# A change to a kernel

A Trainium2 kernel in Tile. Each change is traced through the code before it is run; then its result is given, and at the end why.

## The inputs

From the reference program:

~~~python
D_MODEL = 1024
BATCH = 1
SEQ = 2048
DEPTH = 1
HEAD_DIM = 64
N_HEADS_A = 8
N_KV_A = 2
N_HEADS_B = 8
N_KV_B = 2
WIDTH_A = N_HEADS_A * HEAD_DIM
WIDTH_B = N_HEADS_B * HEAD_DIM
MIX_WIDTH = WIDTH_A + WIDTH_B
Q_BLOCK = 128
WINDOW = 128
GRID_W = 64
ROPE_THETA = 10000.0
EPS = 1e-6
D_FF = ((8 * D_MODEL + 3 * 256 - 1) // (3 * 256)) * 256
IN_COLS = (N_HEADS_A + 2 * N_KV_A + N_HEADS_B + 2 * N_KV_B) * HEAD_DIM
SPLITS = tuple(int(s) for s in np.cumsum([WIDTH_A, N_KV_A * HEAD_DIM, N_KV_A * HEAD_DIM,
                                           WIDTH_B, N_KV_B * HEAD_DIM])[:])
kernel_name = "hybrid_axial_global_windowed_sink_gqa_encoder"
_drawn_inputs = setup_inputs
def setup_inputs(seed: int = 0) -> dict:
    key = jax.random.key(seed)
    ks = jax.random.split(key, 16)
    f32 = jnp.float32
    def gain(k, n):
        return 1.0 + 0.05 * jax.random.normal(k, (DEPTH, n), f32)
    def dense(k, fan_in, fan_out):
        return jax.random.normal(k, (DEPTH, fan_in, fan_out), f32) * fan_in ** -0.5
    return {
        "x": jax.random.normal(ks[0], (BATCH, SEQ, D_MODEL), f32),
        "norm_mix_pre": gain(ks[1], D_MODEL),
        "w_in": dense(ks[2], D_MODEL, IN_COLS),
        "q_norm_a": gain(ks[3], HEAD_DIM),
        "k_norm_a": gain(ks[4], HEAD_DIM),
        "sink_b": 0.5 * jax.random.normal(ks[5], (DEPTH, N_HEADS_B), f32),
        "group_norm_a": gain(ks[6], WIDTH_A),
        "group_norm_b": gain(ks[7], WIDTH_B),
        "w_out": dense(ks[8], MIX_WIDTH, D_MODEL),
        "norm_mix_post": gain(ks[9], D_MODEL),
        "norm_ffn_pre": gain(ks[10], D_MODEL),
        "w_gate": dense(ks[11], D_MODEL, D_FF),
        "w_up": dense(ks[12], D_MODEL, D_FF),
        "w_down": dense(ks[13], D_FF, D_MODEL),
        "norm_ffn_post": gain(ks[14], D_MODEL),
    }
def setup_inputs(seed=0):
    import zlib
    import numpy as np
    out = dict(_drawn_inputs(seed))
    spreads = {}
    factors = {'sink_b': 8.0}
    for name, (base, spread) in spreads.items():
        noise = np.random.default_rng([zlib.crc32(name.encode()), seed]).standard_normal(out[name].shape)
        drawn = base * np.exp(spread * noise) if base else spread * noise
        out[name] = __import__('jax').numpy.asarray(drawn.astype(out[name].dtype))
    for name, factor in factors.items():
        out[name] = (out[name] * factor).astype(out[name].dtype)
    return out
~~~

## The kernel

This version passes the check below. Parts that the changes do not touch are left out, as marked.

~~~python
from contextlib import ExitStack
import numpy as np
import concourse.bass as bass
import concourse.tile as tile
from concourse import mybir
from concourse.masks import make_identity
from concourse._compat import with_exitstack
F32 = mybir.dt.float32
F32R = mybir.dt.float32r
AF = mybir.ActivationFunctionType
ALU = mybir.AluOpType
AX = mybir.AxisListType
PSUM = bass.MemoryType.PSUM
DRAM = bass.MemoryType.DRAM
P = 128
S = 2048
D = 1024
NT = S // P
NK = D // P
HD = 64
DFF = 2816
NFF = DFF // P
CH = 512
NCH = S // CH
TPC = CH // P
EPS = 1e-6
SAFE_SCORE = 40.0
AHEAD = 3
LATE = 2
HP = 0
GAP = 400
# ... lines 32 to 37 stand in the diff
    return ap.bitcast(F32R)
ROWS = (slice(0, HD), slice(HD, P))
def mix(*streams):
    live = [[0.0, total, gen] for total, gen in streams]
    while live:
        s = min(live, key=lambda e: e[0] / e[1])
        try:
            s[0] += next(s[2])
        except StopIteration:
            live.remove(s)
def chain(*gens):
    for g in gens:
        yield from g
class Layer:
    def __init__(self, ctx, tc, ins, out):
# ... lines 53 to 55 left out
        nc = self.nc
        dram = ctx.enter_context(tc.tile_pool(name="dram", bufs=1, space=DRAM))
        def scratch(name, shape, n):
            return [dram.tile(shape, F32, name=f"{name}{i}") for i in range(n)]
        self.QA = scratch("QA", [P, 2, 512], NT)
        self.K1D = scratch("K1D", [4, P, 2, P], NT // 4)
        self.K2D = scratch("K2D", [4, HD + 1, 2, P], NT // 4)
        self.VD = scratch("VD", [4, P, 2, 192], NT // 4)
        self.OB = scratch("OB", [P, 512], NT)
# ... lines 65 to 70 stand in the diff
        make_identity(nc, self.ident)
        self.z1 = cp.tile([P, P], F32R, name="z1")
        nc.vector.memset(f32(self.z1)[:, 0:HD], 0.0)
        nc.vector.memset(f32(self.z1)[:, HD:P], 1.0)
        self.ones2 = cp.tile([P, 2], F32, name="ones2")
        nc.vector.memset(self.ones2, 1.0)
        self.mhalf = cp.tile([P, 16], F32, name="mhalf")
        nc.vector.memset(self.mhalf, -0.5)
        self.sink_b = cp.tile([P, 8], F32, name="sink_b")
        self.sink_c = cp.tile([8, 1], F32, name="sink_c")
# ... lines 81 to 86 stand in the diff
        p = c.enter_context(self.tc.tile_pool(name=name, bufs=bufs, side=side, reuse_waits="tile", **kw))
        return p, c.close
    def load(self, dst, src):
        self.nc.sync.dma_start(out=dst, in_=src)
    def bcast_row(self, dst, src):
        self.load(dst, src.partition_broadcast(P))
    def rsqrt(self, out, ssq, n, w):
        nc = self.nc
        ms = self.sm.tile([P, 16], F32, tag="ms", name="ms")
        nc.vector.tensor_scalar(ms[:, :w], ssq, 1.0 / n, EPS, op0=ALU.mult, op1=ALU.add)
        nc.gpsimd.tensor_tensor(out, ms[:, :w], self.mhalf[:, :w], op=ALU.pow)
    def bank(self, pool, tag, bufs=1):
        return pool.tile([P, 512], F32, tag=tag, bufs=bufs, name=tag)
    def mm_bank(self):
        return self.bank(self.ps, "mm", 3)
    def run(self):
        nc, tc = self.nc, self.tc
        self.ps, close_ps = self.pool("ps", psum=True)
        self.bp, close_b = self.pool("bp", 2)
        ps_p, close_pp = self.pool("ps_p", psum=True, side="right")
        self.ps_p = ps_p
        self.wp, close_w = self.pool("wp", 2, side="right")
        self.load(self.gpre, self.i["norm_mix_pre"].rearrange("(k p) -> p k", p=P))
# ... lines 110 to 115 left out
        self.load_w_in(2, NK)
        for g in (self.prep(0), self.prep(1)):
            for _ in g:
                pass
        mix((2 * 15552, self.proj((0, 1))), (24000, self.wait(20000, self.prep(2))))
        for t in range(2, NT):
# ... lines 122 to 128 left out
            b += [self.prep(t + 1)] if t + 1 < NT else []
            b += [self.bmax(t - 2)]
            mix((15552, self.proj((t,))), (10500, chain(*b)))
        for _ in chain(self.battn(NT - 3), self.heads(NT - 1)):
            pass
        close_w()
        close_pp()
        self.ap, close_a = self.pool("ap", 2, side="right")
        self.ps_a, close_pa = self.pool("ps_a", psum=True, side="right")
        self.load_kv()
        reg = nc.values_load(self.flag[0:1, 0:1], min_val=0, max_val=1)
        with tc.If(reg > 0):
            self.shifts()
        self.load_shift(0)
        tail = chain(self.bmax(NT - 2), self.battn(NT - 2), self.bmax(NT - 1), self.battn(NT - 1))
        self.stream = self.attn()
        self.unit = 0
        mix((18000, tail), (36000, self.take(32 + LAG)))
# ... lines 147 to 167 stand in the diff
    def small_consts(self):
        nc = self.nc
        gains = self.sm.tile([1, 2, HD], F32, tag="gains", bufs=1, name="gains")
        big = self.sm.tile([1, 4], F32, tag="big", bufs=1, name="big")
        for j, nm in enumerate(("q_norm_a", "k_norm_a")):
            self.load(gains[:, j], self.i[nm].rearrange("(o d) -> o d", o=1))
        nc.vector.tensor_tensor(gains, gains, gains, op=ALU.mult)
        nc.vector.tensor_reduce(big[:, 0:2], gains, axis=AX.X, op=ALU.max)
# ... lines 176 to 181 stand in the diff
            for h in range(2):
                self.load(self.gg[ROWS[h], 4 * j:4 * j + 4],
                          self.i[nm][256 * h:256 * h + 256].rearrange("(p d) -> d p", d=HD))
    def b_consts(self):
        nc, bp = self.nc, self.bp
        self.G = self.wp.tile([P, 2, 2, HD], F32, tag="G", bufs=1, name="G")
        for j, nm in enumerate(("q_norm_a", "k_norm_a")):
            self.bcast_row(self.G[:, j, 0, :], self.i[nm])
            self.bcast_row(self.G[:, j, 1, 0:32], self.i[nm][32:64])
            self.bcast_row(self.G[:, j, 1, 32:64], self.i[nm][0:32])
        nc.vector.tensor_scalar(self.G[:, 0], self.G[:, 0], 0.125, None, op0=ALU.mult)
        self.band = bp.tile([P, 3 * P], F32, tag="band", bufs=1, name="band")
        nc.gpsimd.memset(self.band, 0.0)
        for cs, sg in ((slice(0, P), 1), (slice(2 * P, 3 * P), -1)):
            nc.gpsimd.affine_select(out=self.band[:, cs], in_=self.band[:, cs], pattern=[[sg, P]],
# ... lines 197 to 199 left out
        for t in range(NT):
            self.load(self.SH[t], zero)
# ... lines 202 to 214 left out
    def load_w_in(self, k0, k1):
        nc, wp = self.nc, self.wp
        w_in = self.i["w_in"].rearrange("(k p) n -> p k n", p=P)
        if k0 == 0:
            self.w_hi = wp.tile([P, NK, 1536], F32R, tag="w_hi", bufs=1, name="w_hi")
            self.w_lo = wp.tile([P, NK, 1536], F32R, tag="w_lo", bufs=1, name="w_lo")
        for k in range(k0, k1):
            for n in range(3):
                raw = self.bp.tile([P, 512], F32, tag=("pf", "ph", "pl")[n], bufs=2, name="wraw")
                if n < 2:
                    self.load(raw, w_in[:, k, 768 * n:768 * n + 512])
                    outs = [[w[:, k, n * 512:(n + 1) * 512].rearrange("p (q g d) -> p g q d", g=2, d=HD)[:, g]
                             for g in range(2)] for w in (self.w_hi, self.w_lo)]
                    srcs = [raw[:, g * 256:(g + 1) * 256].rearrange("p (q d) -> p q d", d=HD) for g in range(2)]
                else:
                    self.load(raw.rearrange("p (a c) -> p a c", a=2),
                              w_in[:, k].rearrange("p (a c) -> p a c", a=2)[:, :, 512:768])
                    outs = [[w[:, k, 1024:1536]] for w in (self.w_hi, self.w_lo)]
                    srcs = [raw]
                for src, hi, lo in zip(srcs, *outs):
                    nc.scalar.activation(hi, src, AF.Copy, scale=self.gpre[:, k:k + 1])
                    nc.vector.scalar_tensor_tensor(lo, src, self.gpre[:, k:k + 1], f32(hi),
                                                   op0=ALU.mult, op1=ALU.subtract)
    def load_x(self, t):
        if t < NT and t not in self.xts:
            x_t = self.wp.tile([P, D], F32, tag="x", name="x_t")
            self.load(x_t, self.i["x"][t * P:(t + 1) * P, :])
            self.xts[t] = x_t
    def prep(self, t):
        nc, wp, sm = self.nc, self.wp, self.sm
        self.load_x(t)
        x_t = self.xts[t]
        tab = wp.tile([P, 4, HD], F32, tag="tab", name="tab")
        self.load(tab, self.i["rope"][t * P:(t + 1) * P])
        hl = []
        for h in range(2):
            tp = self.bank(self.ps, "oo", 2) if t == 2 else self.mm_bank()
            for k in range(4):
                nc.tensor.transpose(out=tp[:, k * P:(k + 1) * P],
                                    in_=x_t[:, (h * 4 + k) * P:(h * 4 + k + 1) * P], identity=self.ident)
            xh = wp.tile([P, 4, P], F32R, tag="xh", bufs=4, name="xh")
            xl = wp.tile([P, 4, P], F32R, tag="xl", bufs=4, name="xl")
            tpv = tp.rearrange("p (k c) -> p k c", k=4)
            nc.scalar.activation(xh, tpv, AF.Copy)
            nc.vector.tensor_tensor(xl, tpv, f32(xh), op=ALU.subtract)
            hl.append((xh, xl))
            yield 436
        ssq = sm.tile([P, 1], F32, tag="ssq", name="ssq")
        nc.scalar.activation(x_t, x_t, AF.Square, accum_out=ssq)
        rstd = sm.tile([P, 2], F32, tag="rstd", name="rstd")
        self.rsqrt(rstd[:, 0:1], ssq, D, 1)
        nc.vector.tensor_scalar(rstd[:, 1:2], rstd[:, 0:1], 0.125, None, op0=ALU.mult)
        TA = wp.tile([P, 2, 2, HD], F32, tag="TA", bufs=1, name="TA")
        nc.gpsimd.tensor_tensor(TA, tab[:, 0:2].unsqueeze(1).broadcast_to([P, 2, 2, HD]), self.G, op=ALU.mult)
# ... lines 269 to 288 left out
    def evac(self, t, pq):
# ... lines 290 to 298 left out
        for j, hi, lo in ((0, va[:, :, HD:P], va[:, :, 0:HD]), (1, vb[:, :, 0, 0:HD], vb[:, :, 1, 0:HD])):
            src = kv[:, j, P:2 * P].rearrange("p (g d) -> p g d", g=2)
# ... lines 301 to 308 left out
    def rope(self, t):
        nc, wp, sm = self.nc, self.wp, self.sm
        hl, rstd, tab, TA = self.pre.pop(t)
# ... lines 312 to 314 left out
        sq = wp.tile([P, 640], F32, tag="rs", bufs=1, name="sq")
# ... lines 316 to 320 left out
        nc.vector.tensor_tensor(a3, a3, f.unsqueeze(2).broadcast_to([P, 10, HD]), op=ALU.mult)
        res = []
        for grp in (1, 0):
            src = nat[:, grp, :].rearrange("p (h d) -> p h d", d=HD)
# ... lines 325 to 342 left out
    def heads(self, t):
# ... lines 344 to 348 left out
        for j, src in ((1, rb), (0, ra)):
            nc.tensor.transpose(out=tk[:, j, :], in_=src[:, 8:10, :].rearrange("p h d -> p (h d)"),
                                identity=self.ident)
# ... lines 352 to 371 left out
        for src, R in ((rb, RB), (ra, RA)):
            tp = self.mm_bank()
# ... lines 374 to 385 left out
    def bmax(self, t):
        nc, bp, sm = self.nc, self.bp, self.sm
# ... lines 388 to 392 left out
        lo = 1 if t == 0 else 0
        hi = 2 if t == NT - 1 else 3
# ... lines 395 to 398 left out
        for h in range(8):
# ... lines 400 to 403 left out
            nc.vector.tensor_tensor_reduce(out=sc[:, 0:n], in0=sc[:, 0:n], in1=self.band[:, lo * P:hi * P],
                                           op0=ALU.add, op1=ALU.max, scale=1.0, scalar=-3.0e38,
                                           accum_out=mx[:, h:h + 1])
            yield 163
        nc.vector.tensor_tensor(mx, mx, self.sink_b, op=ALU.max)
        tp = self.mm_bank()
# ... lines 410 to 423 left out
    def battn(self, t):
# ... lines 425 to 431 left out
        for u in range(len(units) + 2):
# ... lines 433 to 450 left out
            if u >= 2:
# ... lines 452 to 456 left out
                V = self.VB[kb % self.NR]
# ... lines 458 to 470 left out
    def load_kv(self):
# ... lines 472 to 474 left out
        self.V = ap.tile([P, NT, 2, 192], F32R, tag="V", bufs=1, name="V")
        self.qt, self.fin = {}, {}
        self.nxy, self.ns = 0, 0
        for q in range(NT // 4):
            ts = slice(4 * q, 4 * q + 4)
# ... lines 480 to 484 left out
    def shifts(self):
        nc, ap, sm = self.nc, self.ap, self.sm
        for t in range(NT):
# ... lines 488 to 500 left out
            tp = self.mm_bank()
# ... lines 502 to 528 left out
        for _ in range(2):
# ... lines 530 to 532 left out
    def take(self, stop):
        while self.unit < stop:
            try:
                with self.tc.high_priority(offset=HP):
                    c = next(self.stream)
            except StopIteration:
                return
            yield c
    def normalize(self, o, den, j):
        cs = slice(j * P, (j + 1) * P)
        self.nc.vector.reciprocal(den[:, cs], den[:, cs])
        self.nc.vector.tensor_tensor(o[:, cs], o[:, cs], den[:, cs], op=ALU.mult)
    def attn(self):
        nc, ap = self.nc, self.ap
        units = [(t, g, kt) for t in range(NT) for g in range(2) for kt in range(NT)]
        pend, acc, XY, out, later, norm = {}, {}, {}, {}, {}, {}
        for u in range(len(units) + AHEAD + LATE + 6):
            self.unit = u
            if u < len(units):
# ... lines 552 to 565 left out
                else:
                    nc.scalar.activation(ph, sc, AF.Copy)
                nc.vector.tensor_tensor(pl, sc, f32(ph), op=ALU.subtract)
                if kt in POOL_KT:
                    a = acc.get((t, g))
                    if a is None:
                        acc[t, g] = ph
                    elif a.dtype == F32R:
                        acc[t, g] = ap.tile([P, 512], F32, tag="acc", name="acc")
                        nc.gpsimd.tensor_tensor(acc[t, g], f32(a), f32(ph), op=ALU.add)
                    else:
                        nc.gpsimd.tensor_tensor(a, a, f32(ph), op=ALU.add)
                pend[u] = ph, pl
                yield 432
            if 0 <= u - AHEAD < len(units):
                t, g, kt = units[u - AHEAD]
                ph, pl = pend.pop(u - AHEAD)
                f, l = kt == 0, kt == NT - 1
                if f:
                    XY[t, g] = self.xy_banks(t)
                X, Y = XY[t, g]
                nc.tensor.matmul(X, lhsT=self.V[:, kt, g, 0:P], rhs=ph, start=f, stop=l)
                nc.tensor.matmul(Y, lhsT=self.V[:, kt, g, HD:192], rhs=pl, start=f, stop=False)
                if kt not in POOL_KT:
                    nc.tensor.matmul(Y, lhsT=self.z1, rhs=ph, start=False, stop=False)
                if l:
                    if g == 0:
                        out[t] = (ap.tile([P, 512], F32, tag="oa", bufs=2, name="oa"),
                                  ap.tile([P, 512], F32, tag="dena", bufs=1, name="dena"))
                    oa = out[t][0]
                    nc.scalar.activation(oa[ROWS[g]], X[HD:P], AF.Copy)
                    nc.vector.tensor_tensor(oa[ROWS[g]], X[0:HD], oa[ROWS[g]], op=ALU.add)
                    later[u + LATE] = t, g
                yield 432
            if u in later:
                t, g = later.pop(u)
                oa, den = out[t]
                X, Y = XY.pop((t, g))
                a = acc.pop((t, g))
                ah = ap.tile([P, 512], F32R, tag="aha", bufs=1, name="aha")
                al = ap.tile([P, 512], F32R, tag="ala", bufs=1, name="ala")
                nc.scalar.activation(ah, a, AF.Copy)
                nc.vector.tensor_tensor(al, a, f32(ah), op=ALU.subtract)
                nc.tensor.matmul(Y, lhsT=self.z1, rhs=ah, start=False, stop=False)
                nc.tensor.matmul(Y, lhsT=self.z1, rhs=al, start=False, stop=True)
                nc.scalar.activation(den[ROWS[g]], Y[HD:P], AF.Copy)
                nc.vector.tensor_tensor(oa[ROWS[g]], Y[0:HD], oa[ROWS[g]], op=ALU.add)
                if g == 1:
                    norm[u + 1] = t, oa, den, 0
                yield 432
            if u in norm:
                t, oa, den, j = norm.pop(u)
                self.normalize(oa, den, j)
                if j < 3:
                    norm[u + 1] = t, oa, den, j + 1
                else:
                    self.fin[t] = oa
    def load_w_out(self):
        nc, op = self.nc, self.op
# ... lines 625 to 631 stand in the diff
            nc.scalar.activation(self.wo_hi[:, j], raw, AF.Copy, scale=self.gg[:, j:j + 1])
            nc.vector.scalar_tensor_tensor(self.wo_lo[:, j], raw, self.gg[:, j:j + 1], f32(self.wo_hi[:, j]),
                                           op0=ALU.mult, op1=ALU.subtract)
    def outproj(self, t):
        nc, op, sm = self.nc, self.op, self.sm
        ob = op.tile([P, 512], F32, tag="ob", bufs=1, name="ob")
        self.load(ob, self.OB[t])
        gs = self.bank(self.ps_a, "ow")
        hl = []
        for j, o in ((1, ob), (0, self.fin.pop(t))):
            h_ = op.tile([P, 512], F32R, tag="oh", name="oh")
            l_ = op.tile([P, 512], F32R, tag="ol", name="ol")
            nc.scalar.activation(h_, o, AF.Copy)
            yield GAP
            nc.vector.tensor_tensor(l_, o, f32(h_), op=ALU.subtract)
            yield GAP
            sq = op.tile([P, 512], F32, tag="sqo", bufs=1, name="sqo")
            nc.scalar.activation(sq, o, AF.Square)
            yield GAP
            rd = op.tile([P, P], F32, tag="rd", bufs=1, name="rd")
            nc.vector.tensor_reduce(rd, sq.rearrange("p (h c) -> p c h", h=4), axis=AX.X, op=ALU.add)
            nc.tensor.matmul(gs[:, 2 * j:2 * j + 2], lhsT=rd, rhs=self.ones2, start=True, stop=True)
            hl.append((h_, l_))
            yield 430
        hl = hl[::-1]
        rg = sm.tile([P, 4], F32, tag="rg", name="rg")
        self.rsqrt(rg, gs[:, 0:4], 512, 4)
        mix_ = op.tile([P, D], F32, tag="mix", bufs=1, name="mix")
        for n in range(2):
            cs = slice(n * 512, (n + 1) * 512)
            for j in range(2):
                h_, l_ = hl[j]
                ps = self.bank(self.ps_a, "ow")
                for p in range(4):
                    pc = slice(p * P, (p + 1) * P)
                    k = 4 * j + p
                    nc.tensor.matmul(ps, lhsT=h_[:, pc], rhs=self.wo_hi[:, k, cs], start=(p == 0), stop=False)
                    yield 216
                    nc.tensor.matmul(ps, lhsT=h_[:, pc], rhs=self.wo_lo[:, k, cs], start=False, stop=False)
                    yield 216
                    nc.tensor.matmul(ps, lhsT=l_[:, pc], rhs=self.wo_hi[:, k, cs], start=False, stop=(p == 3))
                    yield 216
                if j == 0:
                    nc.scalar.activation(mix_[:, cs], ps, AF.Copy, scale=rg[:, 0:1])
                else:
                    nc.vector.scalar_tensor_tensor(mix_[:, cs], ps, rg[:, 2:3], mix_[:, cs],
# ... lines 678 to 822 stand in the diff
_INS = ["x", "norm_mix_pre", "w_in", "q_norm_a", "k_norm_a", "sink_b", "group_norm_a", "group_norm_b", "w_out",
        "norm_mix_post", "norm_ffn_pre", "w_gate", "w_up", "w_down", "norm_ffn_post"]
def rope_tables():
    rows = S // 64
    row = np.repeat(np.arange(rows, dtype=np.float32), 64)
    col = np.tile(np.arange(64, dtype=np.float32), rows)
    fa = (10000.0 ** (-np.arange(16) / 16)).astype(np.float32)
    fb = (10000.0 ** (-np.arange(32) / 32)).astype(np.float32)
    ang_a = np.concatenate([row[:, None] * fa[None], col[:, None] * fa[None]], axis=-1)
    ang_b = np.arange(S, dtype=np.float32)[:, None] * fb[None]
    t = np.empty((S, 4, HD), np.float32)
# ... lines 834 to 838 left out
def kernel(**inputs):
    import concourse.bacc as _bacc
    from concourse.bass_utils import run_bass_kernel_spmd as _run
# ... lines 842 to 850 left out
    out = nc.dram_tensor("out_0_dram", (S, D), F32, kind="ExternalOutput").ap()
# ... lines 852 to 854 left out
    return r.results[0]["out_0_dram"].reshape(1, S, D)
~~~

## The check

Each version is built for the chip and then run in the instruction-level simulator with its race detector on. The run must end, and the outputs must be finite and agree with the reference within bounds. A version can fail by a data race, a semaphore race, a deadlock, NaN or inf, wrong values, a read of memory that it has not written, or a refusal by the build. The simulator fills memory that was never written with NaN and refuses most reads of bytes that still belong to an earlier tile. Tile gives a tile its slot at its first write; tiles of one tag take their slots in the order in which the code first writes them, while other ready work may be reordered; a deadlock over slots is found when the kernel is built.

## Change 1, to the kernel above

~~~diff
--- before.py
+++ after.py
@@ -32,6 +32,13 @@
 LAG = AHEAD + LATE + 7
 POOL_KT = tuple(k for k in range(NT) if k not in (7, 14, 15))
 DVE_HI = ()
+PREP_NS = 500
+GU_ORDER = (1, 6, 2, 7, 5, 4, 3)
+FX_P = (1, 6)
+W_BUFS = 5
+WD_BUFS = 18
+TAIL = 3
+XR = 3
 def f32(ap):
     return ap.bitcast(F32)
 def r32(ap):
@@ -65,6 +72,9 @@
         self.SH = scratch("SH", [8, P], NT)
         self.MX = scratch("MX", [P, D], NT)
         self.X2 = scratch("X2", [P, D], NT)
+        self.XA = [scratch(f"XA{c}_", [P, 2, 4, P], 4) for c in range(2)]
+        self.XB = [scratch(f"XB{c}_", [P, 5, 4, P], 4) for c in range(2)]
+        self.AC = [scratch(f"AC{c}_", [P, 7, CH], NFF // 2) for c in range(2)]
         cp = ctx.enter_context(tc.tile_pool(name="const", bufs=1))
         self.sm = ctx.enter_context(tc.tile_pool(name="small", bufs=3))
         self.ident = cp.tile([P, P], F32, name="ident")
@@ -81,6 +91,7 @@
         self.flag = cp.tile([1, 1], mybir.dt.int32, name="flag")
         self.gg = cp.tile([P, 8], F32, name="gg")
         self.gpre = cp.tile([P, NK], F32, name="gpre")
+        self.gf = cp.tile([P, NK], F32, name="gf")
     def pool(self, name, bufs=1, side="left", psum=False):
         kw = {"space": PSUM} if psum else {}
         c = ExitStack()
@@ -147,21 +158,51 @@
         close_b()
         self.op, close_op = self.pool("op", 2)
         self.load_w_out()
+        self.ffn_consts(self.op)
+        early = {6 + (i * 8) // 8: i for i in range(8)}
         for t in range(1, NT):
-            mix((33000, self.take(32 * t + 32 + LAG)), (11300 + 9 * GAP, self.outproj(t - 1)))
+            side = [self.outproj(t - 1)]
+            if t in early:
+                side.append(self.ffn_prep(early[t], lambda: self.op.tile([P, D], F32, tag="xr", bufs=XR, name="xr"),
+                                          lambda: self.bank(self.ps_a, "ow")))
+            mix((33000, self.take(32 * t + 32 + LAG)), (11300 + 9 * GAP + 8 * PREP_NS * (len(side) - 1), chain(*side)))
         for _ in self.take(1 << 30):
             pass
         close_a()
         close_ps()
-        self.fp, close_f = self.pool("fp", 2, side="right")
+        self.wg = self.i["w_gate"].rearrange("(k p) n -> p k n", p=P)
+        self.wu = self.i["w_up"].rearrange("(k p) n -> p k n", p=P)
+        self.fx, close_fx = self.pool("fx", side="right")
         self.ps_g, close_g = self.pool("ps_g", psum=True)
-        self.ffn_consts()
-        mix((12000, self.outproj(NT - 1)), (12000, self.ffn_prep(0)))
+        self.ngu = 0
+        for _ in self.outproj(NT - 1):
+            pass
         close_op()
         close_pa()
-        self.run_ffn()
+        self.fl, close_fl = self.pool("fl")
+        self.ps_h, close_h = self.pool("ps_h", psum=True, side="right")
+        self.ffn_consts(self.fl)
+        NJ = NFF // 2
+        for c in range(2):
+            X = {}
+            def sweep(c=c, X=X):
+                for j in range(NJ):
+                    yield from self.gate_up(c, j, X, j == 0)
+            if c == 0:
+                prep = chain(*(self.ffn_prep(t, self.st, self.gu_bank) for t in range(8, NT)))
+                mix((NJ * 56 * 648, sweep()), (8 * 9 * PREP_NS, self.wait(3000, prep)))
+            else:
+                for _ in sweep():
+                    pass
+        close_fl()
+        close_fx()
+        self.fd, close_fd = self.pool("fd", side="right")
+        self.gfp = self.fd.tile([P, D], F32, tag="gfp", bufs=1, name="gfp")
+        self.bcast_row(self.gfp, self.i["norm_ffn_post"])
+        self.down()
+        close_fd()
+        close_h()
         close_g()
-        close_f()
     def wait(self, ns, gen):
         yield ns
         yield from gen
@@ -176,6 +217,7 @@
         nc.vector.tensor_tensor(big[:, 2:3], big[:, 0:1], big[:, 1:2], op=ALU.mult)
         nc.vector.tensor_scalar(big[:, 3:4], big[:, 2:3], (SAFE_SCORE / 8.0) ** 2, None, op0=ALU.is_gt)
         nc.vector.tensor_copy(self.flag, big[:, 3:4])
+        self.load(self.gf, self.i["norm_ffn_pre"].rearrange("(k p) -> p k", p=P))
         self.bcast_row(self.sink_b, self.i["sink_b"])
         self.load(self.sink_c, self.i["sink_b"].rearrange("(p o) -> p o", o=1))
         for j, nm in ((0, "group_norm_a"), (1, "group_norm_b")):
@@ -625,7 +667,7 @@
         self.wo_hi = op.tile([P, 8, D], F32R, tag="wo_hi", bufs=1, name="wo_hi")
         self.wo_lo = op.tile([P, 8, D], F32R, tag="wo_lo", bufs=1, name="wo_lo")
         for j in range(8):
-            raw = op.tile([P, D], F32, tag="xr", name="woraw")
+            raw = op.tile([P, D], F32, tag="xr", bufs=XR, name="woraw")
             for h in range(2):
                 r0 = 512 * (j // 4) + 256 * h + HD * (j % 4)
                 self.load(raw[ROWS[h]], self.i["w_out"][r0:r0 + HD])
@@ -678,145 +720,258 @@
                                                    op0=ALU.mult, op1=ALU.add)
                 yield GAP
         self.load(self.MX[t], mix_)
-    def ffn_consts(self):
-        self.gf = self.fp.tile([P, D], F32, tag="gf", bufs=1, name="gf")
-        self.bcast_row(self.gf, self.i["norm_ffn_pre"])
-        self.gpost = self.fp.tile([P, D], F32, tag="gpost", bufs=1, name="gpost")
+    def ffn_consts(self, pool):
+        self.gpost = pool.tile([P, D], F32, tag="gpost", bufs=1, name="gpost")
         self.bcast_row(self.gpost, self.i["norm_mix_post"])
-        self.wg = self.i["w_gate"].rearrange("(k p) n -> p k n", p=P)
-        self.wu = self.i["w_up"].rearrange("(k p) n -> p k n", p=P)
-        self.wd = self.i["w_down"].rearrange("(f p) n -> p f n", p=P)
-    def run_ffn(self):
-        self.fl, close_fl = self.pool("fl", 2)
-        self.ps_d, close_d = self.pool("ps_d", psum=True, side="right")
-        self.gfp = self.fl.tile([P, D], F32, tag="gfp", bufs=1, name="gfp")
-        self.bcast_row(self.gfp, self.i["norm_ffn_post"])
-        for ch in range(NCH):
-            h = self.h
-            a = []
-            for f in range(NFF):
-                a.append(self.gate_up(h, f))
-            stash, sq = {}, {}
-            for n in range(2):
-                acc = self.down(a, n, ch == NCH - 1 and n == 1)
-                self.finish(ch, n, acc, stash, sq)
-                if n == 0 and ch + 1 < NCH:
-                    for _ in self.ffn_prep(ch + 1):
-                        pass
-        close_fl()
-        close_d()
-    def ffn_prep(self, ch):
-        nc, fp, sm = self.nc, self.fp, self.sm
-        hh = fp.tile([P, NK, CH], F32R, tag="hh", bufs=1, name="hh")
-        hl = fp.tile([P, NK, CH], F32R, tag="hl", bufs=1, name="hl")
-        self.h = hh, hl
-        for i in range(TPC):
-            t = ch * TPC + i
-            m_t = fp.tile([P, D], F32, tag="mix", bufs=1, name="mix_t")
-            self.load(m_t, self.MX[t])
-            x_t = fp.tile([P, D], F32, tag="x2", name="x2")
-            self.load(x_t, self.i["x"][t * P:(t + 1) * P, :])
-            s2 = sm.tile([P, 2], F32, tag="s2", name="s2")
-            r2 = sm.tile([P, 2], F32, tag="r2", name="r2")
-            for j in range(2):
-                for n in range(2):
-                    junk = fp.tile([P, 512], F32, tag="silu", name="junkp")
-                    cs = slice(n * 512, (n + 1) * 512)
-                    s1 = sm.tile([P, 2], F32, tag="s1", name="s1") if n == 0 else s1
-                    nc.scalar.activation(junk, (m_t, x_t)[j][:, cs], AF.Square, accum_out=s1[:, n:n + 1])
-                nc.vector.tensor_tensor(s2[:, j:j + 1], s1[:, 0:1], s1[:, 1:2], op=ALU.add)
-                self.rsqrt(r2[:, j:j + 1], s2[:, j:j + 1], D, 1)
-                if j == 0:
-                    nc.vector.scalar_tensor_tensor(m_t, m_t, r2[:, 0:1], self.gpost, op0=ALU.mult, op1=ALU.mult)
-                    nc.vector.tensor_tensor(x_t, x_t, m_t, op=ALU.add)
-                    self.load(self.X2[t], x_t)
-            nc.vector.scalar_tensor_tensor(x_t, x_t, r2[:, 1:2], self.gf, op0=ALU.mult, op1=ALU.mult)
-            for b in range(2):
-                tp = self.bank(self.ps_g, "gu", 4)
+    def ffn_prep(self, t, tile, bank):
+        nc, sm = self.nc, self.sm
+        c, q, late = t // 8, t % 4, t % 8 >= 4
+        m_t = tile()
+        self.load(m_t, self.MX[t])
+        x_t = tile()
+        self.load(x_t, self.i["x"][t * P:(t + 1) * P, :])
+        xt = tile()
+        s2 = sm.tile([P, 2], F32, tag="s2", name="s2")
+        r2 = sm.tile([P, 2], F32, tag="r2", name="r2")
+        nc.scalar.activation(xt, m_t, AF.Square, accum_out=s2[:, 0:1])
+        self.rsqrt(r2[:, 0:1], s2[:, 0:1], D, 1)
+        yield PREP_NS
+        nc.vector.scalar_tensor_tensor(m_t, m_t, r2[:, 0:1], self.gpost, op0=ALU.mult, op1=ALU.mult)
+        yield PREP_NS
+        nc.vector.tensor_tensor(x_t, x_t, m_t, op=ALU.add)
+        self.load(self.X2[t], x_t)
+        yield PREP_NS
+        nc.scalar.activation(xt, x_t, AF.Square, accum_out=s2[:, 1:2])
+        self.rsqrt(r2[:, 1:2], s2[:, 1:2], D, 1)
+        yield PREP_NS
+        nc.vector.tensor_scalar(x_t, x_t, r2[:, 1:2], None, op0=ALU.mult)
+        xv = xt.rearrange("p (s k c) -> p s k c", s=2, k=4)
+        yield PREP_NS
+        for s in range(2):
+            tp = bank()
+            for k in range(4):
+                nc.tensor.transpose(out=tp[:, k * P:(k + 1) * P],
+                                    in_=x_t[:, (4 * s + k) * P:(4 * s + k + 1) * P], identity=self.ident)
+            nc.vector.tensor_tensor(xv[:, s], tp.rearrange("p (k c) -> p k c", k=4),
+                                    self.gf[:, 4 * s:4 * s + 4].unsqueeze(2).broadcast_to([P, 4, P]), op=ALU.mult)
+            yield PREP_NS
+        if not late:
+            self.load(self.XA[c][q], xv)
+            return
+        self.load(self.XB[c][q][:, 0], xv[:, 1])
+        xo = tile()
+        ov = xo.rearrange("p (s k c) -> p s k c", s=2, k=4)
+        self.load(ov, self.XA[c][q])
+        for j in range(2):
+            d = tile().rearrange("p (s k c) -> p s k c", s=2, k=4)
+            if j == 0:
+                nc.gpsimd.tensor_tensor(d[:, 0], xv[:, 0], ov[:, 0], op=ALU.subtract)
+                nc.gpsimd.tensor_tensor(d[:, 1], xv[:, 1], xv[:, 0], op=ALU.subtract)
+                d0 = d
+            else:
+                nc.gpsimd.tensor_tensor(d[:, 0], xv[:, 1], d0[:, 0], op=ALU.subtract)
+                nc.gpsimd.tensor_tensor(d[:, 1], d[:, 0], ov[:, 1], op=ALU.subtract)
+            self.load(self.XB[c][q][:, 1 + 2 * j:3 + 2 * j], d)
+            yield PREP_NS
+    X_SRC = {1: (0, 0), 2: (0, 1), 3: (1, 0), 5: (1, 1), 7: (1, 2), 6: (1, 3), 4: (1, 4)}
+    def x_combo(self, c, p):
+        nc = self.nc
+        pool = self.fx if p in FX_P else self.fl
+        xh = pool.tile([P, 4, CH], F32R, tag=f"xh{p}", bufs=1, name=f"xh{p}")
+        xl = pool.tile([P, 4, CH], F32R, tag=f"xl{p}", bufs=1, name=f"xl{p}")
+        b, s = self.X_SRC[p]
+        for h in range(2):
+            st = self.st().rearrange("p (q k c) -> p q k c", q=2, k=4)
+            for q in range(2):
+                self.load(st[:, q], (self.XA, self.XB)[b][c][2 * h + q][:, s])
+            cs = slice(2 * h * P, (2 * h + 2) * P)
+            hi = xh[:, :, cs].rearrange("p k (q c) -> p q k c", q=2)
+            lo = xl[:, :, cs].rearrange("p k (q c) -> p q k c", q=2)
+            for q in range(2):
+                nc.scalar.activation(hi[:, q], st[:, q], AF.Copy)
+                nc.vector.tensor_tensor(lo[:, q], st[:, q], f32(hi[:, q]), op=ALU.subtract)
+        return xh, xl
+    def st(self):
+        return self.fl.tile([P, D], F32, tag="st", bufs=4, name="st")
+    def w_load(self, w, j):
+        nc, fx = self.nc, self.fx
+        raw = fx.tile([P, NK, 2 * P], F32, tag="wraw", bufs=2, name="wraw")
+        self.load(raw, w[:, :, 2 * P * j:2 * P * (j + 1)])
+        A = {(r, s): raw[:, 4 * s:4 * s + 4, r * P:(r + 1) * P] for r in (0, 1) for s in (0, 1)}
+        S = {i: fx.tile([P, 4, P], F32, tag=f"s{i}", bufs=1, name=f"s{i}") for i in range(1, 5)}
+        self.sums(nc.gpsimd, S, A[0, 0], A[0, 1], A[1, 0], A[1, 1])
+        return {1: A[0, 0], 2: A[0, 1], 3: S[4], 4: A[1, 1], 5: S[1], 6: S[2], 7: S[3]}
+    def sums(self, eng, S, a11, a12, a21, a22):
+        eng.tensor_tensor(S[1], a21, a22, op=ALU.add)
+        eng.tensor_tensor(S[2], S[1], a11, op=ALU.subtract)
+        eng.tensor_tensor(S[3], a11, a21, op=ALU.subtract)
+        eng.tensor_tensor(S[4], a12, S[2], op=ALU.subtract)
+    def gate_up(self, c, j, X, fresh):
+        nc, fx = self.nc, self.fx
+        gate = {}
+        for u, w in enumerate((self.wg, self.wu)):
+            ops = self.w_load(w, j)
+            bank, o = {}, {}
+            def sb(name, bufs):
+                return fx.tile([P, CH], F32, tag=f"{name}{u}", bufs=bufs, name=name)
+            def done(key, src):
+                if u == 0:
+                    nc.scalar.activation(o[key], src, AF.Silu)
+                    gate[key] = o[key]
+                else:
+                    eng = nc.vector if key in ("11", "12") else nc.gpsimd
+                    eng.tensor_tensor(gate[key], gate[key], src, op=ALU.mult)
+            for p in GU_ORDER:
+                if fresh and u == 0:
+                    X[p] = self.x_combo(c, p)
+                xh, xl = X[p]
+                wh = fx.tile([P, 4, P], F32R, tag="wh", bufs=W_BUFS, name="wh")
+                wl = fx.tile([P, 4, P], F32R, tag="wl", bufs=W_BUFS, name="wl")
+                nc.scalar.activation(wh, ops[p], AF.Copy)
+                nc.vector.tensor_tensor(wl, ops[p], f32(wh), op=ALU.subtract)
+                first = p not in (2, 3)
+                ps = bank[p] = self.gu_bank() if first else bank[{2: 1, 3: 5}[p]]
                 for k in range(4):
-                    nc.tensor.transpose(out=tp[:, k * P:(k + 1) * P],
-                                        in_=x_t[:, (4 * b + k) * P:(4 * b + k + 1) * P], identity=self.ident)
-                tpv = tp.rearrange("p (k c) -> p k c", k=4)
-                d = hh[:, 4 * b:4 * b + 4, i * P:(i + 1) * P]
-                nc.scalar.activation(d, tpv, AF.Copy)
-                nc.vector.tensor_tensor(hl[:, 4 * b:4 * b + 4, i * P:(i + 1) * P], tpv, f32(d), op=ALU.subtract)
-                yield 436
-    def gate_up(self, h, f):
-        nc, fp, fl = self.nc, self.fp, self.fl
-        hh, hl = h
-        ps = []
-        for w in (self.wg, self.wu):
-            raw = fp.tile([P, NK, P], F32, tag="wraw", bufs=2, name="wraw")
-            self.load(raw, w[:, :, f * P:(f + 1) * P])
-            wh = fp.tile([P, NK, P], F32R, tag="wh", bufs=3, name="wh")
-            wl = fp.tile([P, NK, P], F32R, tag="wl", bufs=3, name="wl")
-            nc.scalar.activation(wh, raw, AF.Copy)
-            nc.vector.tensor_tensor(wl, raw, f32(wh), op=ALU.subtract)
-            o = self.bank(self.ps_g, "gu", 4)
-            for k in range(NK):
-                nc.tensor.matmul(o, lhsT=wh[:, k, :], rhs=hh[:, k, :], start=(k == 0), stop=False)
-                nc.tensor.matmul(o, lhsT=wh[:, k, :], rhs=hl[:, k, :], start=False, stop=False)
-                nc.tensor.matmul(o, lhsT=wl[:, k, :], rhs=hh[:, k, :], start=False, stop=(k == NK - 1))
-            ps.append(o)
-        s = fp.tile([P, 512], F32, tag="silu", name="silu")
-        nc.scalar.activation(s, ps[0], AF.Silu)
-        nc.vector.tensor_tensor(s, ps[1], s, op=ALU.mult)
-        ah = fl.tile([P, 512], F32R, tag="ah", bufs=NFF, name="ah")
-        al = fl.tile([P, 512], F32R, tag="al", bufs=NFF, name="al")
-        nc.scalar.activation(ah, s, AF.Copy)
-        nc.vector.tensor_tensor(al, s, f32(ah), op=ALU.subtract)
+                    nc.tensor.matmul(ps, lhsT=wh[:, k, :], rhs=xh[:, k, :], start=(first and k == 0), stop=False)
+                    nc.tensor.matmul(ps, lhsT=wh[:, k, :], rhs=xl[:, k, :], start=False, stop=False)
+                    nc.tensor.matmul(ps, lhsT=wl[:, k, :], rhs=xh[:, k, :], start=False, stop=(k == 3))
+                    yield 648
+                if p == 1:
+                    o["11"] = sb("c11", 2 - u)
+                    nc.scalar.activation(o["11"], ps, AF.Copy)
+                elif p == 6:
+                    o["12"] = sb("c12", 2 - u)
+                    nc.vector.tensor_tensor(o["12"], ps, o["11"], op=ALU.add)
+                elif p == 7:
+                    o["21"] = sb("c21", 2 - u)
+                    nc.vector.tensor_tensor(o["21"], ps, o["12"], op=ALU.add)
+                elif p == 5:
+                    o["22"] = sb("c22", 2 - u)
+                    nc.vector.tensor_tensor(o["22"], ps, o["21"], op=ALU.add)
+                    done("22", o["22"])
+                elif p == 4:
+                    nc.vector.tensor_tensor(o["21"], o["21"], ps, op=ALU.subtract)
+                    done("21", o["21"])
+                elif p == 3:
+                    nc.vector.tensor_tensor(o["12"], ps, o["12"], op=ALU.add)
+                    done("12", o["12"])
+                elif p == 2:
+                    done("11", ps)
+        S = dict(zip((1, 2, 3, 4), (o["11"], o["12"], o["21"], o["22"])))
+        self.sums(nc.gpsimd, S, gate["11"], gate["21"], gate["12"], gate["22"])
+        for p, src in ((1, gate["11"]), (2, gate["21"]), (3, S[4]), (4, gate["22"]), (5, S[1]), (6, S[2]), (7, S[3])):
+            self.load(self.AC[c][j][:, p - 1], src)
+    def gu_bank(self):
+        self.ngu += 1
+        return self.bank(self.ps_g, "gu", 5) if self.ngu % 8 < 5 else self.bank(self.ps_h, "gv", 3)
+    NJ = NFF // 2
+    B_SRC = {1: (0, 0), 2: (1, 0), 3: (1, 1)}
+    def wd_quarter(self, j, r, n):
+        st = self.fd.tile([P, CH], F32, tag="wdr", bufs=4, name="wdr")
+        f = 2 * j + r
+        self.load(st, self.i["w_down"][f * P:(f + 1) * P, n * CH:(n + 1) * CH])
+        return st
+    def wd_combo(self, p, j):
+        nc, fd = self.nc, self.fd
+        if p in self.B_SRC:
+            src = self.wd_quarter(j, *self.B_SRC[p])
+        elif p == 5:
+            src = self.T[j] = fd.tile([P, CH], F32, tag=f"T{j}", bufs=1, name=f"T{j}")
+            nc.gpsimd.tensor_tensor(src, self.wd_quarter(j, 0, 1), self.wd_quarter(j, 0, 0), op=ALU.subtract)
+        elif p == 6:
+            src = self.T[j]
+            nc.gpsimd.tensor_tensor(src, self.wd_quarter(j, 1, 1), src, op=ALU.subtract)
+        elif p == 4:
+            src = self.T[j]
+            nc.gpsimd.tensor_tensor(src, src, self.wd_quarter(j, 1, 0), op=ALU.subtract)
+        else:
+            src, b = self.wd_quarter(j, 1, 1), self.wd_quarter(j, 0, 1)
+            nc.gpsimd.tensor_tensor(src, src, b, op=ALU.subtract)
+        wh = fd.tile([P, CH], F32R, tag="wdh", bufs=WD_BUFS, name="wdh")
+        wl = fd.tile([P, CH], F32R, tag="wdl", bufs=WD_BUFS, name="wdl")
+        nc.scalar.activation(wh, src, AF.Copy)
+        nc.vector.tensor_tensor(wl, src, f32(wh), op=ALU.subtract)
+        return wh, wl
+    def a_combo(self, p, c, j):
+        nc, fd = self.nc, self.fd
+        st = fd.tile([P, CH], F32, tag="ar", bufs=3, name="ar")
+        self.load(st, self.AC[c][j][:, p - 1])
+        ah = fd.tile([P, CH], F32R, tag="ah", bufs=4, name="ah")
+        al = fd.tile([P, CH], F32R, tag="al", bufs=4, name="al")
+        nc.scalar.activation(ah, st, AF.Copy)
+        nc.vector.tensor_tensor(al, st, f32(ah), op=ALU.subtract)
         return ah, al
-    def down(self, a, n, last):
-        nc, fp = self.nc, self.fp
-        cs = slice(n * 512, (n + 1) * 512)
-        acc = [self.bank(self.ps_d, "dn", 3) if i < 3 else self.bank(self.ps_g, "dn3") for i in range(TPC)]
-        GROUP = 3
-        ends = list(range(1, NFF - GROUP + 1)) + [NFF] if last else list(range(1, NFF + 1))
-        f0 = 0
-        for f1 in ends:
-            ws = []
-            for f in range(f0, f1):
-                if f % 2 == 0:
-                    raw = fp.tile([P, 2, 512], F32, tag="wraw", bufs=2, name="wdraw")
-                    self.load(raw, self.wd[:, f:f + 2, cs])
-                wh = fp.tile([P, 512], F32R, tag="wdh", bufs=GROUP, name="wdh")
-                wl = self.fl.tile([P, 512], F32R, tag="wdl", bufs=GROUP, name="wdl")
-                nc.scalar.activation(wh, raw[:, f % 2, :], AF.Copy)
-                nc.vector.tensor_tensor(wl, raw[:, f % 2, :], f32(wh), op=ALU.subtract)
-                ws.append((f, wh, wl))
-            for i in range(TPC):
-                tok = slice(i * P, (i + 1) * P)
-                for f, wh, wl in ws:
-                    ah, al = a[f]
-                    nc.tensor.matmul(acc[i], lhsT=ah[:, tok], rhs=wh, start=(f == 0), stop=False)
-                    nc.tensor.matmul(acc[i], lhsT=ah[:, tok], rhs=wl, start=False, stop=False)
-                    nc.tensor.matmul(acc[i], lhsT=al[:, tok], rhs=wh, start=False, stop=(f == NFF - 1))
-            f0 = f1
+    def down_product(self, p, c, W, last=False):
+        nc = self.nc
+        acc = [self.gu_bank() for _ in range(4)]
+        ends = list(range(1, self.NJ - TAIL + 1)) + [self.NJ] if last else range(1, self.NJ + 1)
+        j0 = 0
+        for j1 in ends:
+            ops = []
+            for j in range(j0, j1):
+                if (p, j) not in W:
+                    W[p, j] = self.wd_combo(p, j)
+                ops.append((j, *self.a_combo(p, c, j), *W[p, j]))
+            for i in range(4):
+                ts = slice(i * P, (i + 1) * P)
+                for j, ah, al, wh, wl in ops:
+                    nc.tensor.matmul(acc[i], lhsT=ah[:, ts], rhs=wh, start=(j == 0), stop=False)
+                    nc.tensor.matmul(acc[i], lhsT=ah[:, ts], rhs=wl, start=False, stop=False)
+                    nc.tensor.matmul(acc[i], lhsT=al[:, ts], rhs=wh, start=False, stop=(j == self.NJ - 1))
+            j0 = j1
         return acc
-    def finish(self, ch, n, acc, stash, sq):
-        nc, fp, fl, sm = self.nc, self.fp, self.fl, self.sm
-        for i in range(TPC):
-            t = ch * TPC + i
-            if n == 0:
-                sq[i] = sm.tile([P, 2], F32, tag="fsq", bufs=5, name="fsq")
-                stash[i] = fl.tile([P, 512], F32, tag="stash", bufs=TPC, name="stash")
-                nc.scalar.activation(stash[i], acc[i], AF.Square, accum_out=sq[i][:, 0:1])
-                nc.vector.tensor_copy(stash[i], acc[i])
-                continue
-            x_t = fp.tile([P, D], F32, tag="x2", name="x2f")
-            self.load(x_t, self.X2[t])
-            junk = fp.tile([P, 512], F32, tag="silu", name="junkf")
-            nc.scalar.activation(junk, acc[i], AF.Square, accum_out=sq[i][:, 1:2])
-            s1 = sm.tile([P, 1], F32, tag="fs1", name="fs1")
-            nc.vector.tensor_tensor(s1, sq[i][:, 0:1], sq[i][:, 1:2], op=ALU.add)
-            r = sm.tile([P, 1], F32, tag="fr", name="fr")
-            self.rsqrt(r, s1, D, 1)
-            nc.vector.scalar_tensor_tensor(stash[i], stash[i], r, self.gfp[:, 0:512], op0=ALU.mult, op1=ALU.mult)
-            nc.vector.tensor_tensor(x_t[:, 0:512], x_t[:, 0:512], stash[i], op=ALU.add)
-            y = fp.tile([P, 512], F32, tag="silu", name="yf")
-            nc.vector.scalar_tensor_tensor(y, acc[i], r, self.gfp[:, 512:], op0=ALU.mult, op1=ALU.mult)
-            nc.vector.tensor_tensor(x_t[:, 512:], x_t[:, 512:], y, op=ALU.add)
-            self.load(self.out[t * P:(t + 1) * P, :], x_t)
+    def down(self):
+        nc, fd = self.nc, self.fd
+        self.T, W = {}, {}
+        C = [[fd.tile([P, 4, CH], F32, tag=f"C{c}{i}", bufs=1, name=f"C{c}{i}") for i in range(4)] for c in range(2)]
+        V = nc.vector.tensor_tensor
+        for p in (1, 5, 6, 7, 4):
+            for c in range(2):
+                acc = self.down_product(p, c, W)
+                p1, p5, u2, u4 = C[c]
+                for i in range(4):
+                    a = acc[i]
+                    if p == 1:
+                        nc.scalar.activation(p1[:, i], a, AF.Copy)
+                    elif p == 5:
+                        nc.scalar.activation(p5[:, i], a, AF.Copy)
+                    elif p == 6:
+                        V(u2[:, i], a, p1[:, i], op=ALU.add)
+                        V(u4[:, i], u2[:, i], p5[:, i], op=ALU.add)
+                    elif p == 7:
+                        V(u2[:, i], a, u2[:, i], op=ALU.add)
+                        V(p5[:, i], u2[:, i], p5[:, i], op=ALU.add)
+                    else:
+                        V(u2[:, i], u2[:, i], a, op=ALU.subtract)
+            W = {}
+        for c in range(2):
+            p1, c22, c21, u4 = C[c]
+            acc = self.down_product(3, c, W)
+            for i in range(4):
+                self.finish(8 * c + 4 + i, c21[:, i], c22[:, i])
+            for i in range(4):
+                V(u4[:, i], acc[i], u4[:, i], op=ALU.add)
+            acc = self.down_product(2, c, W, last=(c == 1))
+            for i in range(4):
+                V(p1[:, i], acc[i], p1[:, i], op=ALU.add)
+                self.finish(8 * c + i, p1[:, i], u4[:, i])
+    def finish(self, t, y0, y1):
+        nc, fd, sm = self.nc, self.fd, self.sm
+        x_t = fd.tile([P, D], F32, tag="x2", bufs=2, name="x2f")
+        self.load(x_t, self.X2[t])
+        sq = sm.tile([P, 2], F32, tag="fsq", name="fsq")
+        s1 = sm.tile([P, 1], F32, tag="fs1", name="fs1")
+        r = sm.tile([P, 1], F32, tag="fr", name="fr")
+        for n, y in enumerate((y0, y1)):
+            junk = fd.tile([P, CH], F32, tag="junk", bufs=1, name="junkf")
+            nc.scalar.activation(junk, y, AF.Square, accum_out=sq[:, n:n + 1])
+        nc.vector.tensor_tensor(s1, sq[:, 0:1], sq[:, 1:2], op=ALU.add)
+        self.rsqrt(r, s1, D, 1)
+        for n, y in enumerate((y0, y1)):
+            cs = slice(n * CH, (n + 1) * CH)
+            nc.vector.scalar_tensor_tensor(y, y, r, self.gfp[:, cs], op0=ALU.mult, op1=ALU.mult)
+            nc.gpsimd.tensor_tensor(x_t[:, cs], x_t[:, cs], y, op=ALU.add)
+        self.load(self.out[t * P:(t + 1) * P, :], x_t)
 @with_exitstack
 def encoder_layer(ctx: ExitStack, tc: tile.TileContext, ins, out):
     Layer(ctx, tc, ins, out).run()
~~~

### Trace

1. Hunks in order.
 - Constants: `XR = 3`, `W_BUFS = 5`, `WD_BUFS = 18`, `GU_ORDER`, `FX_P`, `TAIL`, `PREP_NS`.
 - DRAM scratch: `XA` (4 per half, [P,2,4,P]), `XB` (4 per half, [P,5,4,P]) and `AC` (11 per half, [P,7,512]).
 - Const tile `gf` [P,8], loaded in `small_consts`.
 - `run`: `ffn_consts(self.op)`, `early`, `ffn_prep` for t = 0..7 inside attention on tags `xr` and `ow`; the pools `fx`, `fl`, `ps_g`, `ps_h`, `fd`; the gate/up sweep, then `down`.
 - `load_w_out`: tag `xr` now has `bufs=XR`.
 - `ffn_prep`, `x_combo`, `w_load`, `gate_up`, `wd_combo`, `a_combo`, `down_product`, `down` and `finish` are rewritten on seven-product 2x2 blocks. `run_ffn` is removed.

2. `early = {6 + (i * 8) // 8: i for i in range(8)}` gives 6→0, 7→1, ..., 13→7. Is `MX[i]` written before it is read? At loop t = 6 + i, `outproj(t - 1)` is `outproj(5 + i)`, and `outproj(i)` was traced five trips before. `chain(*side)` also places the prep after that trip's outproj. The load of `MX[i]` therefore follows its store through a tracked DRAM tile. No stale read here.

3. PSUM for the early prep: `self.bank(self.ps_a, "ow")` has one buffer. Each `tp` gets four transposes and one Vector read, then is free; the outproj in the same chain has already ended. For the Vector multiply, `tp` is the only PSUM input and `gf` is in SBUF. GpSimd only receives `xv`, `ov`, `d` and `d0`, all SBUF. These operands are legal.

4. Slots of tag `xr` for t = 0..3 (`late` false). The tiles are `m_t`, `x_t` and `xt`. First writes: `m_t` by its load, `x_t` by its load, `xt` by the Square. Three slots suffice, and the function returns after storing `XA[c][q]`. The next prep's three tiles wait for the releases of these, none of which depends on later tiles.

5. Slots of `xr` for t = 4..7, for example t = 4 at loop trip 10: c = 0, q = 0, `late` true. Call the slots s0, s1, s2.
 - `m_t` in s0, `x_t` in s1, `xt` in s2.
 - `m_t` is last read by `nc.vector.tensor_tensor(x_t, x_t, m_t, op=ALU.add)`, so s0 becomes free.
 - `x_t` is last read by the transposes of s = 1, so s1 becomes free.
 - `xo = tile()` is first written by `self.load(ov, self.XA[c][q])` and takes one free slot.
 - j = 0: `d = tile()...` is first written by `nc.gpsimd.tensor_tensor(d[:, 0], xv[:, 0], ov[:, 0], ...)` and takes the other. It is kept as `d0`.
 Now `xt`, `xo` and `d0` hold all three slots.

6. Can any of the three be released before j = 1 writes its own tile? The j = 1 lines are `nc.gpsimd.tensor_tensor(d[:, 0], xv[:, 1], d0[:, 0], op=ALU.subtract)` and `nc.gpsimd.tensor_tensor(d[:, 1], d[:, 0], ov[:, 1], op=ALU.subtract)`.
 - `xt` (as `xv`) is read by the first, which is the first write of the new `d`.
 - `d0` is read by that same instruction.
 - `xo` (as `ov`) is read by the second, which needs the output of the first.
 A tile is released after all its accessors. Each of the three releases depends on an instruction that needs the fourth slot, and the fourth slot needs one of those releases. Four tiles are live at once, against `XR = 3`.

7. Does something widen the tag? The lambda is `self.op.tile([P, D], F32, tag="xr", bufs=XR, name="xr")`; `load_w_out` uses the same `bufs=XR`. All six calls of `tile()` in a late prep pass through that lambda under one tag. `reuse_waits="tile"` on the pool is an option about waits; on the printed lines it adds no slot. Reordering other ready work does not help either, because the cycle lies in data dependencies within one prep. The condition `t % 8 >= 4` is met at compile time for t = 4, 5, 6, 7, so no runtime branch skips it.

8. The same code in the second phase uses `st` with `bufs=4`. There `xt`, `xo`, `d0` and the last `d` occupy exactly four. A `st` tile of `x_combo` in between is read only by its own copies and subtracts, so it frees itself. That path has enough slots, which isolates the shortage to the `op` pool.

9. Algebra, briefly. Weights: S1 = A21+A22, S2 = S1−A11, S3 = A11−A21, S4 = A12−S2. Inputs: `XB` holds X22 at 0, T1 = X12−X11 and T3 = X22−X12 at 1 and 2, then T2 = X22−T1 and T4 = T2−X21 at 3 and 4. `X_SRC` maps 5→T1, 7→T3, 6→T2, 4→T4, as the Winograd form requires. U2 = P1+P6, U3 = U2+P7, "22" = U3+P5, "21" = U3−P4, "12" = U2+P5+P3 through the shared bank of 5 and 3, "11" = P1+P2 through the shared bank of 1 and 2. The shared bank is read between the groups, and product 2 starts without `start`, so it accumulates onto written columns as intended. For "12", the bank already holds P5 when P3 is added. Values look right.

10. Space in `fd`: `wdr` 8192, `T` 22528, `wdh`+`wdl` 73728, `ar` 6144, `ah`+`al` 16384, `C` 65536, `x2` 8192, `junk` 2048, `gfp` 4096, in all 206848 bytes per partition. The Trainium skill gives about 208 KiB usable, leaving about 6,000. The const pool takes about 1312, and printed `small` tags about 1504. Some `small` tags stand in omitted lines, so the remainder cannot be settled; no refusal follows from the printed lines. PSUM in that phase is `gu` 5 + `gv` 3 = 8 banks, the full number.

11. Weighing. Step 6 gives a cycle that is certain on every schedule: the fourth `xr` tile of a late early-prep needs a slot whose holders are all read by, or after, its own first write. The space in step 10 is tight but not shown to overflow, and the values in step 9 hold. The forecast is that the scheduler finds no slot to give and the build reports a deadlock at the first late prep, t = 4.

Verdict before the run: it deadlocks (chance of passing: 4 in 100).

### Result

The version deadlocked.

~~~text
DeadlockException: Deadlock detected!
Tile xr_12715 (needed by I-12716, InstTensorTensor from kernel.py::772) is waiting for a slot of tag 'xr' (without tag= or offset=, a tile's tag is its name) of pool 'op' (bufs=3); all of that tag's slots are held by xr_12658, xr_12709, xr_12711.
Tile ob_14272 (needed by I-14273, InstDMACopy from kernel.py::101) is waiting for a slot of tag 'ob' (without tag= or offset=, a tile's tag is its name) of pool 'op' (bufs=1); all of that tag's slots are held by ob_13755.
Tile oh_13758 (needed by I-13760, InstActivation from kernel.py::686) is waiting for a slot of tag 'oh' (without tag= or offset=, a tile's tag is its name) of pool 'op' (bufs=2); all of that tag's slots are held by oh_13241, oh_13281.
Tile sqo_13781 (needed by I-13782, InstActivation from kernel.py::691) is waiting for a slot of tag 'sqo' (without tag= or offset=, a tile's tag is its name) of pool 'op' (bufs=1); all of that tag's slots are held by sqo_13305.
Tile rd_13319 (needed by I-13320, InstTensorReduce from kernel.py::694) is waiting for a slot of tag 'rd' (without tag= or offset=, a tile's tag is its name) of pool 'op' (bufs=1); all of that tag's slots are held by rd_13268.
Tile oa_14354 (needed by I-14356, InstActivation from kernel.py::638) is waiting for a slot of tag 'oa' (without tag= or offset=, a tile's tag is its name) of pool 'ap' (bufs=2); all of that tag's slots are held by oa_13325, oa_13842.
Tile oo_14370 (needed by I-14372, InstMatmult from kernel.py::630) is waiting for a slot of tag 'oo' (without tag= or offset=, a tile's tag is its name) of pool 'ps' (bufs=2); all of that tag's slots are held by oo_14095, oo_14369.
Tile mm_14440 (needed by I-14441, InstMatmult from kernel.py::601) is waiting for a slot of tag 'mm' (without tag= or offset=, a tile's tag is its name) of pool 'ps' (bufs=3); all of that tag's slots are held by mm_14376, mm_14403, mm_14415.
[cut]
~~~

## Trying a fix

Step 6 found it: waiting `xr_12715` is the second `d`; holders `xr_12658`, `xr_12709`, `xr_12711` are `xt`, `xo`, `d0`. Reusing dead `ov` saves a slot. Same slip in `down`: products 3 and 2 keep 22 weight pairs against `WD_BUFS = 18`; finishing product 3 first cures it.

~~~diff
--- before.py
+++ after.py
@@ -764,5 +764,5 @@
         self.load(ov, self.XA[c][q])
         for j in range(2):
-            d = tile().rearrange("p (s k c) -> p s k c", s=2, k=4)
+            d = tile().rearrange("p (s k c) -> p s k c", s=2, k=4) if j == 0 else ov
             if j == 0:
                 nc.gpsimd.tensor_tensor(d[:, 0], xv[:, 0], ov[:, 0], op=ALU.subtract)
@@ -952,4 +952,6 @@
             for i in range(4):
                 V(u4[:, i], acc[i], u4[:, i], op=ALU.add)
+        for c in range(2):
+            p1, c22, c21, u4 = C[c]
             acc = self.down_product(2, c, W, last=(c == 1))
             for i in range(4):
~~~

A late prep now peaks at three `xr` tiles. `ov[:, 0]` is dead after `j == 0`, and `ov[:, 1]` is overwritten by its own last reader. In `down`, product 3 releases its 11 pairs during `c = 1`, before product 2 holds its own, so 18 suffice. No tile is added. The first deadlock may still hide another fault; that is the main doubt. Chance of passing: 77 in 100.

The patched version stopped with an error in the simulator.

~~~text
RuntimeError: I-15268: start=False matmul into gu_15198 outside an open accumulation group in that PSUM bank (none started, already stopped, or the data belongs to another group): missing start=True?
~~~

### A second try, on top of the first

The first deadlock is gone and a fault it hid shows. `gu_15198` belongs to `gate_up`: its product 1 ends with `stop=(k == 3)`, closing the group. Product 2 takes the same bank by `bank[{2: 1, 3: 5}[p]]`, and `first` is false, so its first matmul has `start=False` with no group open. Product 3 repeats the slip on product 5's bank; step 9 took this continuation for sound. The sums can be formed outside PSUM. This needs no read of an open group: each product gets its own bank and start. P2 is added to `o["11"]`, which holds P1 and was last read by product 6. P5 is added to `o["12"]`, last read by product 7, before P3.

~~~diff
--- before.py
+++ after.py
@@ -812,5 +812,5 @@
         for u, w in enumerate((self.wg, self.wu)):
             ops = self.w_load(w, j)
-            bank, o = {}, {}
+            o = {}
             def sb(name, bufs):
                 return fx.tile([P, CH], F32, tag=f"{name}{u}", bufs=bufs, name=name)
@@ -830,8 +830,7 @@
                 nc.scalar.activation(wh, ops[p], AF.Copy)
                 nc.vector.tensor_tensor(wl, ops[p], f32(wh), op=ALU.subtract)
-                first = p not in (2, 3)
-                ps = bank[p] = self.gu_bank() if first else bank[{2: 1, 3: 5}[p]]
+                ps = self.gu_bank()
                 for k in range(4):
-                    nc.tensor.matmul(ps, lhsT=wh[:, k, :], rhs=xh[:, k, :], start=(first and k == 0), stop=False)
+                    nc.tensor.matmul(ps, lhsT=wh[:, k, :], rhs=xh[:, k, :], start=(k == 0), stop=False)
                     nc.tensor.matmul(ps, lhsT=wh[:, k, :], rhs=xl[:, k, :], start=False, stop=False)
                     nc.tensor.matmul(ps, lhsT=wl[:, k, :], rhs=xh[:, k, :], start=False, stop=(k == 3))
@@ -849,4 +848,5 @@
                     o["22"] = sb("c22", 2 - u)
                     nc.vector.tensor_tensor(o["22"], ps, o["21"], op=ALU.add)
+                    nc.vector.tensor_tensor(o["12"], ps, o["12"], op=ALU.add)
                     done("22", o["22"])
                 elif p == 4:
@@ -857,5 +857,6 @@
                     done("12", o["12"])
                 elif p == 2:
-                    done("11", ps)
+                    nc.vector.tensor_tensor(o["11"], ps, o["11"], op=ALU.add)
+                    done("11", o["11"])
         S = dict(zip((1, 2, 3, 4), (o["11"], o["12"], o["21"], o["22"])))
         self.sums(nc.gpsimd, S, gate["11"], gate["21"], gate["12"], gate["22"])
~~~

All seven products open and close their own group, so no matmul with `start=False` meets a closed one. The sums stay P1+P2 and U2+P5+P3. Each bank is released by its own evacuation, so seven banks per weight in place of five make no slot cycle, and no SBUF tile is added. `down_product` already starts at `j == 0`. What remains is the numerical bound and the phases the simulator had not reached. Chance of passing: 85 in 100.

The patched version passed the check.

The check now passes, and both slot shortages and the closed-group matmuls are cured for it; the patched version was not run on a chip. No run tested the `down` hunk alone. The patch gives up summing P2 and P3 in PSUM and adds two Vector adds per weight. The first try's "before product 2 holds its own" is false: 18 - 11 = 7 of its pairs may hold slots sooner.

## Why change 1 failed

Two rules decide this. A tile gets its slot at its first write and gives it back after its last accessor. Before the change `load_w_out` was the user of `xr` in `op`, with one short-lived tile per trip. The same rule applies to `W` in `down`: the old loop carried product 3's 11 pairs past product 2's 11, and the tag has 18 slots. That follows from the code; no run showed it.

The simulator adds a rule of its own for this kernel's matmuls: one with `start=False` needs an open accumulation group in its bank, and `stop=True` closes the group. The old kernel kept each sum in one group, from its `start` to its `stop`. On trn2 the Trainium skill's PSUM page says otherwise: the stop flag has no observable effect, written bits stay set until the next start in that bank and quadrant, and Vector or Scalar accesses leave them alone. So the sharing of banks is refused by the simulator, while those bits would have let it accumulate. The second patch meets the simulator's rule and mends no sum that trn2 would have got wrong.

On a chip. The build stops while the instructions are being ordered, so no program exists and nothing reaches a chip.

The trace in hindsight. Steps 5 and 6 decided the first failure and hold; step 7 closed the escape through a wider tag, and its six `tile()` calls recount correctly.

Step 9 has the algebra right, but its "as intended" for product 2 fails in this check: the first group had been closed by `stop=(k == 3)`. It followed the written bits and left out whether a group was open.

Step 3 says that GpSimd only receives `xv`, `ov`, `d` and `d0`, which is false: the `pow` in `rsqrt` also gives it `ms`, `mhalf` and `r2`. These are in SBUF too, so the step's conclusion holds.

The 206848 bytes in step 10 recount correctly. Its doubt about space is settled by the passing run, since the patched version changes no buffer count and adds no SBUF tile. The t = 4 of step 11 is likely: the message gives no t.

Missed: the count of live pairs in the last loop of `down`. Step 10 multiplied `WD_BUFS` into bytes without asking whether 18 was enough.

To carry over. At each new tile's first write, count it and the tiles of its tag still to be used, including those that this same instruction reads and those kept in a dictionary across trips, and compare with `bufs` for every caller. A count above `bufs` is a deadlock when none of those tiles can have its last use before the new tile gets its slot. For the simulator, find for each matmul with `start=False` the start that opened its group and check that no `stop=True` lies between them.
